# Per-tile hand-off of the mixed activations from attention to the output projection, and a new spread of the modulation row products over the attention loop

A Trainium2 kernel in raw Bass, reviewed for correctness before it was run.

## The reference

~~~python
import math
import jax, jax.numpy as jnp
from jax import lax
import numpy as np
D_MODEL = 1024
BATCH = 1
SEQ = 128
DEPTH = 2
DEC_BATCH = 1
DEC_SEQ = 512
PAST_LEN = 128
GRID_W = 64
H_A = 4
DQK_A = 64
DV_A = 128
QK_W_A = H_A * 2 * DQK_A
W_A = H_A * DV_A
G_B = 4
DG_B = 64
W_B = G_B * DG_B
CHUNK_B = 128
H_C = 4
DK_C = 64
DV_C = 64
WK_C = H_C * DK_C
W_C = H_C * DV_C
CHUNK_C = 64
MIX_W = W_A + W_B + W_C
OFF_QA = 0
OFF_KA = OFF_QA + QK_W_A
OFF_VA = OFF_KA + QK_W_A
OFF_UB = OFF_VA + W_A
OFF_VB = OFF_UB + W_B
OFF_IC = OFF_VB + W_B
OFF_FC = OFF_IC + W_C
OFF_QC = OFF_FC + 2 * WK_C
OFF_GC = OFF_QC + 2 * WK_C
N_IN = OFF_GC + W_C
Q_BLOCK = 128
ROPE_THETA = 10000.0
N_EXP = 16
N_GROUP = 4
EXP_PER_GROUP = N_EXP // N_GROUP
TOP_K = 2
GROUP_TOP = 2
D_FF_E = 512
MOE_BLOCK = 128
LN_EPS = 1e-5
ALPHA = (2 * DEPTH) ** 0.25
BETA = (8 * DEPTH) ** -0.25
kernel_name = 'hybrid_diffusion_step'
def layer_norm(x, g, b):
    xf = x.astype(jnp.float32)
    mu = xf.mean(-1, keepdims=True)
    var = jnp.square(xf - mu).mean(-1, keepdims=True)
    y = (xf - mu) * lax.rsqrt(var + LN_EPS)
    return (y * g.astype(jnp.float32) + b.astype(jnp.float32)).astype(x.dtype)
def rms_norm(x, g):
    xf = x.astype(jnp.float32)
    y = xf * lax.rsqrt(jnp.mean(xf * xf, -1, keepdims=True) + LN_EPS)
    return (y * g.astype(jnp.float32)).astype(x.dtype)
def ada_modulation(cond, w, b):
    m = jax.nn.silu(cond) @ w + b
    return m.reshape(cond.shape[0], 6, D_MODEL)
def modulate(x, shift, scale):
    return x * (1 + scale[:, None, :]) + shift[:, None, :]
def axial_rope(x):
    L = x.shape[1]
    rows_n = L // GRID_W
    row = jnp.repeat(jnp.arange(rows_n), GRID_W).astype(jnp.float32)
    col = jnp.tile(jnp.arange(GRID_W), rows_n).astype(jnp.float32)
    half = DQK_A // 2
    quarter = half // 2
    inv = ROPE_THETA ** (-jnp.arange(quarter, dtype=jnp.float32) / quarter)
    def rot(xp, pos):
        ang = pos[:, None] * inv
        cos = jnp.cos(ang)[None, :, None, None, :]
        sin = jnp.sin(ang)[None, :, None, None, :]
        x1, x2 = xp[..., :quarter], xp[..., quarter:]
        return jnp.concatenate([x1 * cos - x2 * sin, x2 * cos + x1 * sin], -1)
    out = jnp.concatenate([rot(x[..., :half], row), rot(x[..., half:], col)], -1)
    return out.astype(x.dtype)
def attn_split(proj):
    B, L = proj.shape[:2]
    q = proj[..., OFF_QA:OFF_QA + QK_W_A].reshape(B, L, H_A, 2, DQK_A)
    k = proj[..., OFF_KA:OFF_KA + QK_W_A].reshape(B, L, H_A, 2, DQK_A)
    v = proj[..., OFF_VA:OFF_VA + W_A].reshape(B, L, H_A, DV_A)
    return q, k, v
def diff_attention(q, k, v, lam):
    B, Lq = q.shape[:2]
    nb = Lq // Q_BLOCK
    qb = q.reshape(B, nb, Q_BLOCK, H_A, 2, DQK_A).swapaxes(0, 1)
    scale = DQK_A ** -0.5
    def one(qblk):
        s = jnp.einsum('bqhmd,bkhmd->bhmqk', qblk, k).astype(jnp.float32) * scale
        p = jax.nn.softmax(s, axis=-1)
        pd = p[:, :, 0] - lam * p[:, :, 1]
        return jnp.einsum('bhqk,bkhe->bqhe', pd.astype(v.dtype), v)
    o = lax.map(one, qb)
    return o.swapaxes(0, 1).reshape(B, Lq, H_A, DV_A)
def diff_attn_out(o, g, lam_init):
    B, L = o.shape[:2]
    return (rms_norm(o, g) * (1.0 - lam_init)).reshape(B, L, W_A)
def chunk_mlp(proj, ln_g, ln_b, w_s, b_s):
    B, L = proj.shape[:2]
    u = jax.nn.gelu(proj[..., OFF_UB:OFF_UB + W_B])
    v = layer_norm(jax.nn.gelu(proj[..., OFF_VB:OFF_VB + W_B]), ln_g, ln_b)
    vr = v.reshape(B, L // CHUNK_B, CHUNK_B, G_B, DG_B)
    mixed = jnp.einsum('gij,bnjgd->bnigd', w_s, vr) + b_s.T[None, None, :, :, None]
    return u * mixed.reshape(B, L, W_B)
def hgrn_lower_bounds(lb_logits):
    p = jax.nn.softmax(lb_logits.astype(jnp.float32), axis=1)
    cs = jnp.cumsum(p, axis=1)
    return cs - cs[:, :1]
def hgrn_scan(q, k, logf, i, s0):
    B, L = q.shape[:2]
    n = L // CHUNK_C
    def chunks(t):
        return t.astype(jnp.float32).reshape(B, n, CHUNK_C, *t.shape[2:]).swapaxes(0, 1)
    mask = jnp.tril(jnp.ones((CHUNK_C, CHUNK_C), bool))[None, :, :, None, None]
    def step(S, inp):
        qc, kc, gc, ic = inp
        b = jnp.cumsum(gc, axis=1)
        o_inter = jnp.einsum('bthd,bhde->bthe', qc * jnp.exp(b), S)
        diff = b[:, :, None] - b[:, None, :]
        dec = jnp.exp(jnp.where(mask, diff, -jnp.inf))
        a = jnp.einsum('bthd,bshd,btshd->bhts', qc, kc, dec)
        o_intra = jnp.einsum('bhts,bshe->bthe', a, ic)
        b_last = b[:, -1]
        S_new = jnp.exp(b_last)[..., None] * S + jnp.einsum(
            'bshd,bshe->bhde', kc * jnp.exp(b_last[:, None] - b), ic)
        return S_new, o_inter + o_intra
    s_fin, o = lax.scan(step, s0.astype(jnp.float32), (chunks(q), chunks(k), chunks(logf), chunks(i)))
    return o.swapaxes(0, 1).reshape(B, L, H_C, DV_C), s_fin
def hgrn_mixer(proj, lb, norm_g, s_fwd0, s_bwd0):
    B, L = proj.shape[:2]
    i = proj[..., OFF_IC:OFF_IC + W_C].reshape(B, L, H_C, DV_C)
    gate = proj[..., OFF_GC:OFF_GC + W_C]
    outs = []
    states = []
    for d, s0 in enumerate((s_fwd0, s_bwd0)):
        fpre = proj[..., OFF_FC + d * WK_C:OFF_FC + (d + 1) * WK_C].astype(jnp.float32)
        q = proj[..., OFF_QC + d * WK_C:OFF_QC + (d + 1) * WK_C].reshape(B, L, H_C, DK_C)
        f = lb[d] + (1.0 - lb[d]) * jax.nn.sigmoid(fpre)
        logf = jnp.log(f).reshape(B, L, H_C, DK_C)
        k = (1.0 - f).reshape(B, L, H_C, DK_C)
        ii = i
        if d == 1:
            q, k, logf, ii = jnp.flip(q, 1), jnp.flip(k, 1), jnp.flip(logf, 1), jnp.flip(ii, 1)
        o, s = hgrn_scan(q, k, logf, ii, s0)
        if d == 1:
            o = jnp.flip(o, 1)
        outs.append(o)
        states.append(s)
    o = rms_norm(outs[0] + outs[1], norm_g.reshape(H_C, DV_C)).astype(proj.dtype)
    o = o.reshape(B, L, W_C) * jax.nn.silu(gate)
    return o, jnp.stack(states, axis=1)
def moe_ffn(h, w_router, router_bias, wg, wu, wd):
    B, L, D = h.shape
    T = B * L
    xt = h.reshape(T, D)
    scores = jax.nn.sigmoid((xt @ w_router).astype(jnp.float32))
    sel = scores + router_bias.astype(jnp.float32)
    gscore = lax.top_k(sel.reshape(T, N_GROUP, EXP_PER_GROUP), GROUP_TOP)[0].sum(-1)
    gbest = jnp.argmax(gscore, axis=-1)
    in_grp = (jnp.arange(N_EXP) // EXP_PER_GROUP)[None, :] == gbest[:, None]
    _, eidx = lax.top_k(jnp.where(in_grp, sel, -jnp.inf), TOP_K)
    wsel = jnp.take_along_axis(scores, eidx, axis=-1)
    wsel = wsel / wsel.sum(-1, keepdims=True)
    A = T * TOP_K
    e_flat = eidx.reshape(-1)
    t_flat = jnp.repeat(jnp.arange(T, dtype=jnp.int32), TOP_K)
    w_flat = wsel.reshape(-1)
    order = jnp.argsort(e_flat)
    e_s, t_s, w_s = e_flat[order], t_flat[order], w_flat[order]
    counts = jax.ops.segment_sum(jnp.ones((A,), jnp.int32), e_flat, num_segments=N_EXP)
    starts = jnp.cumsum(counts) - counts
    pcounts = (counts + MOE_BLOCK - 1) // MOE_BLOCK * MOE_BLOCK
    pends = jnp.cumsum(pcounts)
    pstarts = pends - pcounts
    dest = pstarts[e_s] + jnp.arange(A, dtype=jnp.int32) - starts[e_s]
    n_blocks = (A + MOE_BLOCK - 1) // MOE_BLOCK + N_EXP
    n_rows = n_blocks * MOE_BLOCK
    row_tok = jnp.zeros((n_rows,), jnp.int32).at[dest].set(t_s)
    row_w = jnp.zeros((n_rows,), jnp.float32).at[dest].set(w_s)
    block_e = jnp.minimum(
        jnp.searchsorted(pends, jnp.arange(n_blocks, dtype=jnp.int32) * MOE_BLOCK, side='right'),
        N_EXP - 1)
    xb = xt[row_tok].reshape(n_blocks, MOE_BLOCK, D)
    def expert_block(args):
        xblk, e = args
        a = jax.nn.silu(xblk @ wg[e]) * (xblk @ wu[e])
        return a @ wd[e]
    yb = lax.map(expert_block, (xb, block_e)).reshape(n_rows, D)
    y = jax.ops.segment_sum(yb * row_w[:, None].astype(yb.dtype), row_tok, num_segments=T)
    return y.reshape(B, L, D)
def residual_ffn(x, m, mixed, w_out, ln_g, ln_b, w_router, router_bias, wg, wu, wd):
    x = layer_norm(ALPHA * x + m[:, 2][:, None, :] * (mixed @ w_out), ln_g[0], ln_b[0])
    h = modulate(x, m[:, 3], m[:, 4])
    y = moe_ffn(h, w_router, router_bias, wg, wu, wd)
    return layer_norm(ALPHA * x + m[:, 5][:, None, :] * y, ln_g[1], ln_b[1])
def setup_inputs(seed: int = 0) -> dict:
    key = jax.random.key(seed)
    ks = jax.random.split(key, 26)
    f32 = jnp.float32
    nrm = lambda k, s: jax.random.normal(k, s, f32)
    return {
        'x_prompt': nrm(ks[0], (BATCH, SEQ, D_MODEL)),
        'x_sample': nrm(ks[1], (DEC_BATCH, DEC_SEQ, D_MODEL)),
        'c': nrm(ks[2], (DEC_BATCH, D_MODEL)),
        'cache_k': nrm(ks[3], (DEC_BATCH, DEPTH, PAST_LEN, H_A, 2, DQK_A)),
        'cache_v': nrm(ks[4], (DEC_BATCH, DEPTH, PAST_LEN, H_A, DV_A)),
        'state_hgrn': 0.5 * nrm(ks[5], (DEC_BATCH, DEPTH, 2, H_C, DK_C, DV_C)),
        'c_ctx': nrm(ks[6], (D_MODEL,)),
        'w_ada': 0.5 * D_MODEL ** -0.5 * nrm(ks[7], (DEPTH, D_MODEL, 6 * D_MODEL)),
        'b_ada': 0.02 * nrm(ks[8], (DEPTH, 6 * D_MODEL)),
        'w_in': D_MODEL ** -0.5 * nrm(ks[9], (DEPTH, D_MODEL, N_IN)),
        'w_out': BETA * MIX_W ** -0.5 * nrm(ks[10], (DEPTH, MIX_W, D_MODEL)),
        'diff_lambda': 0.1 * nrm(ks[11], (DEPTH, 4, DQK_A)),
        'attn_norm_g': 1.0 + 0.02 * nrm(ks[12], (DEPTH, DV_A)),
        'mlp_ln_g': 1.0 + 0.02 * nrm(ks[13], (DEPTH, W_B)),
        'mlp_ln_b': 0.02 * nrm(ks[14], (DEPTH, W_B)),
        'w_spatial': CHUNK_B ** -0.5 * nrm(ks[15], (DEPTH, G_B, CHUNK_B, CHUNK_B)),
        'b_spatial': 1.0 + 0.02 * nrm(ks[16], (DEPTH, G_B, CHUNK_B)),
        'hgrn_lb': nrm(ks[17], (2, DEPTH, WK_C)),
        'hgrn_norm_g': 1.0 + 0.02 * nrm(ks[18], (DEPTH, W_C)),
        'ln_g': 1.0 + 0.02 * nrm(ks[19], (DEPTH, 2, D_MODEL)),
        'ln_b': 0.02 * nrm(ks[20], (DEPTH, 2, D_MODEL)),
        'w_router': D_MODEL ** -0.5 * nrm(ks[21], (D_MODEL, N_EXP)),
        'router_bias': 0.01 * nrm(ks[22], (N_EXP,)),
        'w_gate': D_MODEL ** -0.5 * nrm(ks[23], (DEPTH, N_EXP, D_MODEL, D_FF_E)),
        'w_up': D_MODEL ** -0.5 * nrm(ks[24], (DEPTH, N_EXP, D_MODEL, D_FF_E)),
        'w_down': BETA * D_FF_E ** -0.5 * nrm(ks[25], (DEPTH, N_EXP, D_FF_E, D_MODEL)),
    }
def reference(x_prompt, x_sample, c, cache_k, cache_v, state_hgrn, c_ctx, w_ada, b_ada, w_in, w_out,
              diff_lambda, attn_norm_g, mlp_ln_g, mlp_ln_b, w_spatial, b_spatial, hgrn_lb, hgrn_norm_g,
              ln_g, ln_b, w_router, router_bias, w_gate, w_up, w_down):
    lb_all = hgrn_lower_bounds(hgrn_lb)
    xp, xs = x_prompt, x_sample
    zero_state = jnp.zeros((xp.shape[0], H_C, DK_C, DV_C), jnp.float32)
    new_k, new_v, new_s = [], [], []
    for l in range(DEPTH):
        lam_init = 0.8 - 0.6 * math.exp(-0.3 * l)
        dl = diff_lambda[l].astype(jnp.float32)
        lam = jnp.exp(jnp.sum(dl[0] * dl[1])) - jnp.exp(jnp.sum(dl[2] * dl[3])) + lam_init
        m_p = ada_modulation(c_ctx[None, :], w_ada[l], b_ada[l])
        h = modulate(xp, m_p[:, 0], m_p[:, 1])
        proj = h @ w_in[l]
        q, k, v = attn_split(proj)
        o_a = diff_attn_out(diff_attention(q, k, v, lam), attn_norm_g[l], lam_init)
        o_b = chunk_mlp(proj, mlp_ln_g[l], mlp_ln_b[l], w_spatial[l], b_spatial[l])
        o_c, s_ctx = hgrn_mixer(proj, lb_all[:, l], hgrn_norm_g[l], zero_state, zero_state)
        mixed = jnp.concatenate([o_a.astype(proj.dtype), o_b, o_c], axis=-1)
        xp = residual_ffn(xp, m_p, mixed, w_out[l], ln_g[l], ln_b[l], w_router, router_bias,
                          w_gate[l], w_up[l], w_down[l])
        new_k.append(k)
        new_v.append(v)
        new_s.append(s_ctx.astype(xp.dtype))
        m_s = ada_modulation(c, w_ada[l], b_ada[l])
        h = modulate(xs, m_s[:, 0], m_s[:, 1])
        proj = h @ w_in[l]
        q, k, v = attn_split(proj)
        q, k = axial_rope(q), axial_rope(k)
        k_all = jnp.concatenate([cache_k[:, l].astype(k.dtype), k], axis=1)
        v_all = jnp.concatenate([cache_v[:, l].astype(v.dtype), v], axis=1)
        o_a = diff_attn_out(diff_attention(q, k_all, v_all, lam), attn_norm_g[l], lam_init)
        o_b = chunk_mlp(proj, mlp_ln_g[l], mlp_ln_b[l], w_spatial[l], b_spatial[l])
        o_c, _ = hgrn_mixer(proj, lb_all[:, l], hgrn_norm_g[l], state_hgrn[:, l, 0], state_hgrn[:, l, 1])
        mixed = jnp.concatenate([o_a.astype(proj.dtype), o_b, o_c], axis=-1)
        xs = residual_ffn(xs, m_s, mixed, w_out[l], ln_g[l], ln_b[l], w_router, router_bias,
                          w_gate[l], w_up[l], w_down[l])
    return (xp, xs, jnp.stack(new_k, axis=1), jnp.stack(new_v, axis=1), jnp.stack(new_s, axis=1))
_drawn_inputs = setup_inputs
def setup_inputs(seed=0):
    import zlib
    import numpy as np
    out = dict(_drawn_inputs(seed))
    spreads = {}
    factors = {'cache_k': 3.676,
     'cache_v': 3.416,
     'state_hgrn': 8.0,
     'diff_lambda': 5.68,
     'attn_norm_g': 30.709,
     'mlp_ln_g': 37.9,
     'mlp_ln_b': 39.354,
     'b_spatial': 37.042,
     'hgrn_norm_g': 40.309}
    for name, (base, spread) in spreads.items():
        noise = np.random.default_rng([zlib.crc32(name.encode()), seed]).standard_normal(out[name].shape)
        drawn = base * np.exp(spread * noise) if base else spread * noise
        out[name] = __import__('jax').numpy.asarray(drawn.astype(out[name].dtype))
    for name, factor in factors.items():
        out[name] = (out[name] * factor).astype(out[name].dtype)
    return out
~~~

## The kernel before

This version passed the check below.

Parts that the change does not touch are left out, as marked.

~~~python
import math
from contextlib import ExitStack
import concourse.bass as bass
from concourse import mybir
from concourse.alu_op_type import AluOpType as ALU
ACT = mybir.ActivationFunctionType
AXX = mybir.AxisListType.X
F32 = mybir.dt.float32
I32 = mybir.dt.int32
U8 = mybir.dt.uint8
P = 128
D = 1024
DEPTH = 2
NT = 5
T = NT * P
KD = D // P
NIN = 3584
HA = 4
DQ = 64
SCALE = DQ ** -0.5
HC = 4
JOBS = [0, 2, 1, 3]
UNITS = [
    *[[(n, 0, 0), (n + 1, 1, 1), (n + 2, 2, 2), (n + 3, 3, 4), (n + 4, 5, 6), (n + 5, 7, 8)] for n in (12, 18)],
    [(24, -1, -1)] + [(25, 0, 0), (26, 1, 2), (27, 3, 4), (28, 5, 6), (29, 7, 8)],
    [(30, 0, 0), (31, 1, 2), (32, 3, 4), (33, 5, 6), (34, 7, 8)]]
ORDER = ([(0, t) for t in range(NT)] + [(1, c) for c in range(5)] + [(2, 0), (2, 4)] + [(2, 2)] + [(3, t) for t in range(NT)]
         + [(2, 1)] + [(4, t) for t in range(NT)] + [(2, 3)] + [(5, t) for t in range(NT)] + [(6, t) for t in range(NT)])
AT = {u: n for n, u in enumerate(ORDER)}
SLOT_OF, USE_OF = [2, 0, 1, 2, 0, 2, 0, 1, 2], [1, 1, 1, 2, 2, 3, 3, 2, 4]
BEFORE = {3: (0, 4), 4: (1, 4), 5: (3, 4), 6: (4, 4), 7: (2, 3), 8: (5, 4)}
LEVELS = [64, 32, 16, 8, 4, 2, 1]
NL = len(LEVELS)
GB = 4
NE = 16
DFF = 512
OVB = 8
CAPS = [256, 256, 192, 192] + [128] * 6 + [64] * 6
BASES = [sum(CAPS[:i]) for i in range(NE)]
NBK = sum(CAPS) // P
NB = NBK + OVB
RUN = [(7, (4, 4)), (0, (0, 0)), (1, (0, 0)), (13, (10, 11)), (2, (1, 1)), (3, (1, 1)), (14, (12, 13)), (4, (2, 2)),
       (5, (2, 3)), (6, (3, 3)), (15, (14, 15)), (8, (5, 5)), (9, (6, 6)), (10, (7, 7)), (11, (8, 8)), (12, (9, 9))]
NSLOT = 8
def moe_matrices():
    order, last = [], {}
    for i, (_, who) in enumerate(RUN):
        new = [s for s in sorted(set(who)) if s not in last]
        order += [(s, j) for j in range(3) for s in new]
        for s in who:
            last[s] = i
    return order, last
MATS, LAST = moe_matrices()
MAT = {m: i for i, m in enumerate(MATS)}
NEG = 1e30
ALPHA = (2 * DEPTH) ** 0.25
EPS = 1e-5
W = 512
SLOT = KD * W
COLS = {"F": 2304, "Q": 2816, "I": 2048, "G": 3328, "UV": 1536, "VA": 1024, "KA": 512, "QA": 0}
N_PJ, N_PJA, N_PJV = 45, 35, 10
N_TR, N_VAR = 6 * NT, 2 + 3 * NT
SLABS = [3, 2]
BIAS2 = [64 * 3 + 96, 64 * 5 + 96]
HALVES = [range(n + (n + 1) // 5 - (n % 5 == 4), n + 1 + (n + 1) // 5) for n in range(20)]
def slab_end(s):
    return next(n for n in range(20) if HALVES[n][-1] >= 8 * s + 7)
C_ID, C_TRI, C_W4, C_W16, C_E128, C_IOTA, C_TOK, C_COS, C_SIN, C_SCAN, C_END = (
    0, 128, 384, 388, 404, 420, 548, 553, 809, 1065, 1710)
def nth(l, per, n):
    return l * per + n
def loadsA(l, j, uses):
    return l * (144, 128, 176)[j] + (16 + 16 * uses + (16 if j == 2 else 0))
def lam_init(l):
    return 0.8 - 0.6 * math.exp(-0.3 * l)
def build_program(nc, A):
    with ExitStack() as ctx:
        def sb(name, shape, dt=F32):
            return ctx.enter_context(nc.sbuf_tensor("sb_" + name, shape, dt))
        def sem(name):
            return ctx.enter_context(nc.semaphore(name))
        def dram(name, shape):
            return nc.dram_tensor(name, shape, F32, kind="Internal").ap()
        mod_dram = dram("mod_dram", [DEPTH, 2, 6 * D])
        tok_dram = dram("tok_dram", [T, D])
        x_dram = dram("x_dram", [T, D])
        exp_dram = dram("exp_dram", [NB * P, D])
        wA = sb("wA", [P, 3 * SLOT])
        x = sb("x", [P, NT, D])
        gate_mod = sb("gate_mod", [P, 2, D])
        cst = sb("cst", [P, C_END])
        masks = sb("masks", [P, 2 * NL + 1, P], U8)
        prm = sb("prm", [P, 1412])
        rw = sb("rw", [P, KD, NE])
        rbias = sb("rbias", [P, NE])
        condT = sb("condT", [P, KD, 2])
        condW = sb("condW", [P, KD, 32])
        small = sb("small", [P, 640])
        ismall = sb("ismall", [P, 80], I32)
        table = sb("table", [P, 2, NE])
        arena = sb("arena", [P, 28956])
        psum = ctx.enter_context(nc.psum_tensor("psum", [P, 4096], F32))
        ident = cst[:, C_ID:C_ID + P]
        def nat(u):
            return x[:, u % 5, (u // 5) * 512:(u // 5) * 512 + 512]
        ar = arena
        def view(off, n, pattern=None, **kw):
            v = ar[:, off:off + n]
            return v.rearrange(pattern, **kw) if pattern else v
        HG = 5120
        hT = view(0, 5120, "p (k t) -> p k t", k=KD)
        kf = view(HG, 2560, "p (c t) -> p c t", c=4)
        qf = view(HG + 2560, 2560, "p (c t) -> p c t", c=4)
        BW = NT * (P + 1)
        bsum = view(HG + 5120, 2 * BW, "p (s w j) -> p s w j", s=2, w=NT)
        bsum2 = view(HG + 5120, 2 * BW, "p (s w) -> p s w", s=2)
        gpad = view(HG + 7700, BW, "p (w j) -> p w j", w=NT)
        gpad2 = view(HG + 7700, BW)
        Qb = view(HG + 8345, 1280, "p (s t) -> p s t", s=2)
        Kb = view(HG + 9625, 1280, "p (s t) -> p s t", s=2)
        Eb = view(HG + 10905, 1280, "p (s t) -> p s t", s=2)
        KEn = view(HG + 12185, 640, "p (w d) -> p w d", w=NT)
        ATT = view(HG + 12825, 2560, "p (r h t) -> p r h t", r=2, h=2)
        AT2 = view(HG + 12825, 2560)
        S = view(HG + 15385, 1792, "p (r s e) -> p r s e", r=2, s=7)
# ... lines 126 to 134 left out
        ropeb = view(28700, 256)
        lnb = view(HG + 11264, 2048, "p (m d) -> p m d", m=2)
        lnb2 = view(8192, 2048, "p (m d) -> p m d", m=2)
        ig = view(22300, 2560, "p (t c) -> p t c", t=NT)
        oc = view(24860, 1280, "p (t c) -> p t c", t=NT)
        uv = view(26140, 2560, "p (t c) -> p t c", t=NT)
        shift2 = view(18432, 4096, "p (y m d) -> p y m d", y=2, m=2)
        hh = view(22528, 2048, "p (s d) -> p s d", s=2)
        hTt = view(24860, 1024, "p (k t) -> p k t", k=KD)
# ... lines 144 to 201 left out
        R = [view(26624 + 80 * i, 80, "p (t e) -> p t e", t=NT) for i in range(12)]
# ... lines 203 to 226 left out
        x_ready, x_spilled, x_back = sem("x_ready"), sem("x_spilled"), sem("x_back")
        m2_in, prm_in, ln1_in = sem("m2_in"), sem("prm_in"), sem("ln1_in")
        m34_in, m5_in, ln2_in, kv_in = sem("m34_in"), sem("m5_in"), sem("ln2_in"), sem("kv_in")
        h_ready, tr_done, tr_evac = sem("h_ready"), sem("tr_done"), sem("tr_evac")
        pj_done, pjA, pjV = sem("pj_done"), sem("pjA_evac"), sem("pjV_evac")
# ... lines 232 to 243 left out
        at_tr, at_evac, pv_done, oa_evac = sem("at_tr"), sem("at_evac"), sem("pv_done"), sem("oa_evac")
        mix_ready, x1_ready = sem("mix_ready"), sem("x1_ready")
        h_stored = [sem("h_stored0"), sem("h_stored1")]
        rt_mm, rt_score, m_ready, rank_mm = sem("rt_mm"), sem("rt_score"), sem("m_ready"), sem("rank_mm")
# ... lines 248 to 272 left out
        def down(l, e):
            return bass.AP(A["w_down"].tensor, (l * NE + e) * (D * DFF), [[D, P], [P * D, 4], [1, D]])
        def rows(name, off, n):
            return bass.AP(A[name].tensor, off, [[0, P], [1, n]])
        def mod_rows(l, m, n):
            return bass.AP(mod_dram.tensor, l * (12 * D) + m * D, [[0, P], [6 * D, 2], [1, n * D]])
        def moe_landed(l, m):
# ... lines 280 to 375 left out
        def _(pe):
# ... lines 377 to 390 left out
            for l in range(DEPTH):
# ... lines 392 to 563 left out
                pe.wait_ge(prm_in, nth(l, 96, 96))
                for t in range(NT):
                    for g in range(GB):
                        out = psum[:, 1536 + t * 256 + g * 64:1536 + t * 256 + g * 64 + 64]
                        mm = pe.matmul(out, wsT[:, g, :], uv[:, t, 256 + g * 64:256 + g * 64 + 64], start=True, stop=True)
                mm.then_inc(sp_mm, 1)
                def region(n):
                    return psum[:, (n % 2) * 1536:(n % 2) * 1536 + 1280]
                def keys(t):
                    return (640, 768, [5]) if t == 0 else (0, 640, list(range(5)))
                def scores(n):
                    t, h = n // 4, n % 4
                    k0, k1, _ = keys(t)
                    if n >= 2:
                        pe.wait_ge(at_evac, nth(l, 20, n - 1))
                    parts = ([(0, 0, P), (1, 0, P)] if t == 0 else
                             [(0, 512, 640), (0, 0, 512), (1, 384, 640), (1, 0, 384)])
                    for i, (m, a, b) in enumerate(parts):
                        r = slice(64 * m, 64 * m + 64)
                        if i == len(parts) - 1:
                            pe.wait_ge(sc_first, nth(l, 20, n + 1))
                        mm = pe.matmul(region(n)[:, m * 640 + a:m * 640 + b], qT[r, h, t * P:(t + 1) * P],
                                       kT[r, h, k0 + a:k0 + b], start=True, stop=True)
                        if i == 0:
                            mm.then_inc(sc_first, 1)
                    mm.then_inc(sc_done, 1)
                def probs_v(n):
                    t, h = n // 4, n % 4
                    pe.wait_ge(at_evac, nth(l, 20, n + 1))
                    if h == 0 and t:
                        pe.wait_ge(oa_evac, nth(l, NT, t))
                    vs = keys(t)[2]
                    for i, s_ in enumerate(vs):
                        mm = pe.matmul(bank(6)[:, h * P:(h + 1) * P], pdT[:, n % 2, i * P:(i + 1) * P],
                                       vv[s_][:, h * P:(h + 1) * P], start=i == 0, stop=i == len(vs) - 1)
                    mm.then_inc(pv_done, 1)
                pe.wait_ge(r_evac, nth(l, 10, 10))
                pe.wait_ge(kv_in, nth(l, 32, 32))
                pe.wait_ge(pjA, nth(l, N_PJA, N_PJA))
                pe.wait_ge(sp_used, l + 1)
                def row_products(h):
                    if h >= 8 * SLABS[l]:
                        return
                    n = h // 2
                    if h % 2 == 0:
                        pe.wait_ge(landed_h[n % 2], l * 96 + 16 * (n // 2 + 1))
                        if n % 4 == 0 and n:
                            pe.wait_ge(row_sum, nth(l, 3, n // 4))
                    mm = ada_products(pieces[n % 2], n % 4, 7, (h % 2,))
                    if h % 2:
                        mm.then_inc(row_mm, 1)
                scores(0)
                for n in range(20):
                    if n + 1 < 20:
                        scores(n + 1)
                    pe.wait_ge(pd_ready, nth(l, 20, n + 1))
                    for i in range(len(keys(n // 4)[2])):
                        mm = pe.transpose(region(n)[:, i * P:(i + 1) * P], pd[:, n % 2, i * P:(i + 1) * P], ident)
                    mm.then_inc(at_tr, 1)
                    if n:
                        probs_v(n - 1)
                    for h_ in HALVES[n]:
                        row_products(h_)
                probs_v(19)
                if l + 1 < DEPTH:
                    pe.wait_ge(row_sum, nth(l, 3, 3))
                    turn_modulation(mrow2[2], 5)
                pe.wait_ge(mix_ready, l + 1)
                for t in range(NT):
                    tile_transposes(NT + t, [oa[:, t, k * P:(k + 1) * P] for k in range(4)]
                                    + [uv[:, t, k * P:(k + 1) * P] for k in range(2)]
                                    + [oc[:, t, k * P:(k + 1) * P] for k in range(2)])
                landed(7)
                landed(8)
                pe.wait_ge(consts, 64)
                def router(t):
                    pe.wait_ge(h_ready, nth(l, NT, t + 1))
                    tile_transposes(2 * NT + t, [hh[:, t % 2, k * P:(k + 1) * P] for k in range(KD)])
                    pe.wait_ge(tr_evac, nth(l, N_TR, 4 * NT + 2 * t + 2))
                    for k in range(KD):
                        mm = pe.matmul(bank(3)[:, t * NE:(t + 1) * NE], hTt[:, k, :], rw[:, k, :],
                                       start=k == 0, stop=k == KD - 1)
                    mm.then_inc(rt_mm, 1)
                for t in range(NT):
                    pe.wait_ge(tr_evac, nth(l, N_TR, 2 * NT + 2 * t + 2))
                    for half in range(2):
                        n = 35 + 2 * t + half
                        if n >= 38:
                            bank_free(n)
                        w = s3(slotA(SLOT_OF[7 + half]))
                        for k in range(KD):
                            mm = pe.matmul(bank(n % 3), hT[:, k, t * P:(t + 1) * P], w[:, k, :],
                                           start=k == 0, stop=k == KD - 1)
                        mm.then_inc(pj_done, 1)
                    if t >= 2:
                        router(t - 2)
                router(NT - 2)
                router(NT - 1)
                pe.wait_ge(m_ready, l + 1)
                pe.matmul(bank(4)[:, 0:96], cst[:, C_TRI + P:C_TRI + 2 * P], before, start=True, stop=False)
                pe.matmul(bank(4)[:, 0:80], cst[:, C_TRI:C_TRI + P], chosen, start=False, stop=True).then_inc(rank_mm, 1)
                pe.wait_ge(at_ready, l + 1)
                for a in range(2 * NT):
                    mm = pe.matmul(bank(5)[:, 0:NB], at_row[:, a, :], at_block[:, a, :],
                                   start=a == 0, stop=a == 2 * NT - 1)
                mm.then_inc(id_mm, 1)
                def tokens_in(i):
                    p = i % 2
                    pe.wait_ge(xg_in[p], l * 128 + 16 * (i // 2 + 1))
                    if i:
                        pe.wait_ge(xT_evac, nth(l, NBK, i))
                    if i >= 2:
                        pe.wait_ge(aT_ready, nth(l, NBK, i - 1))
                    for k in range(KD):
                        mm = pe.transpose(psum[:, 3072 + k * P:3072 + (k + 1) * P], xg[p][:, k * P:(k + 1) * P], ident)
                    mm.then_inc(xT_done, 1)
                def product(out, act_T, i, j, kn, cs):
                    a, b = RUN[i][1]
                    parts = [(a, slice(0, P))] if a == b else [(a, slice(0, 64)), (b, slice(64, P))]
                    for s_, r in parts:
                        pe.wait_ge(*moe_landed(l, MAT[s_, j]))
                    for k in range(kn):
                        for s_, r in parts:
                            w = s3(moe_slots[MAT[s_, j] % NSLOT], kn)
                            mm = pe.matmul(out[r, :], act_T[:, k, r], w[:, k, cs], start=k == 0, stop=k == kn - 1)
                    return mm
                def hidden(i, j):
                    product(bank(2 * (i % 2) + j), xgT[i % 2], i, j, KD, slice(0, DFF)).then_inc((gate_done, up_done)[j], 1)
                def turn_hidden(i):
                    pe.wait_ge(a_ready, nth(l, NBK, i + 1))
                    if i + 1 < NBK:
                        pe.wait_ge(xT_evac, nth(l, NBK, i + 2))
                    for q in range(4):
                        mm = pe.transpose(bank(6)[:, q * P:(q + 1) * P], sg[i % 2][:, q * P:(q + 1) * P], ident)
                    mm.then_inc(aT_done, 1)
                def outputs(i):
                    pe.wait_ge(aT_ready, nth(l, NBK, i + 1))
                    for half, evac in enumerate((yA_evac, yB_evac)):
                        if i:
                            pe.wait_ge(evac, nth(l, NBK, i))
                        product(bank(4 + half), aT[i % 2], i, 2, 4, slice(half * W, (half + 1) * W)).then_inc(y_done, 1)
                tokens_in(0)
                for i in range(NBK):
                    pe.wait_ge(xT_evac, nth(l, NBK, i + 1))
                    hidden(i, 0)
                    if i + 1 < NBK:
                        tokens_in(i + 1)
                    hidden(i, 1)
                    if i:
                        outputs(i - 1)
# ... lines 714 to 753 left out
        def _(act):
# ... lines 755 to 757 left out
            act.dma_start(rw[:], A["w_router"].rearrange("(k p) e -> p k e", p=P)).then_inc(consts, 16)
            act.dma_start(rbias[:], rows("router_bias", 0, NE)).then_inc(consts, 16)
            act.dma_start(lbt, A["lbT"]).then_inc(consts, 16)
            act.dma_start(lamb, bass.AP(A["diff_lambda"].tensor, 0, [[0, P], [1, DEPTH * 256]])
# ... lines 762 to 771 left out
            for l in range(DEPTH):
                act.dma_start(ag, rows("attn_norm_g", l * 128, 128)).then_inc(prm_in, 16)
                act.dma_start(hg, rows("hgrn_norm_g", l * 256, 256)).then_inc(prm_in, 16)
                act.dma_start(mg, rows("mlp_ln_g", l * 256, 256)).then_inc(prm_in, 16)
                act.dma_start(mb, rows("mlp_ln_b", l * 256, 256)).then_inc(prm_in, 16)
                act.dma_start(wsT.rearrange("p g i -> p (g i)"), bass.AP(A["wsT"].tensor, l * (P * 512), [[512, P], [1, 512]])).then_inc(prm_in, 16)
                act.dma_start(bsT, bass.AP(A["bsT"].tensor, l * (P * 4), [[4, P], [1, 4]])).then_inc(prm_in, 16)
# ... lines 779 to 871 left out
                                dst = bass.AP(A["new_s"].tensor, l * 32768 + (dr * 16384 + (c - 2 + c - 2 + h) * 4096), [[64, 64], [1, 64]])
                                act.dma_start(dst, S[64 * h:64 * h + 64, dr, (1, 0)[dr], 64 * h:64 * h + 64]).then_inc(out_s, 16)
                act.wait_ge(o_mm, nth(l, 4, 4))
                act.dma_start(kT[:, :, 0:P], bass.AP(A["kcT"].tensor, l * 65536, [[512, P], [P, 4], [1, P]])).then_inc(kv_in, 16)
                for u in range(10):
                    act.wait_ge(r_tr, nth(l, 10, u + 1))
                    t = u % 5
                    if u < 5:
                        k0 = 640 if t == 0 else t * P
                        dst = kT[:, :, k0:k0 + P]
                    else:
                        dst = qT[:, :, t * P:(t + 1) * P]
                    act.activation(dst, bank(7 if u % 2 else 6).rearrange("p (h t) -> p h t", h=HA), ACT.Copy,
                                   scale=1.0 if u < 5 else SCALE).then_inc(r_evac, 1)
                for s_ in range(SLABS[l]):
                    for g in range(4):
                        r0 = 32 * g
                        if s_ == 2 and g < 2:
                            act.dma_start(mrow2[s_][r0:r0 + 2, :], ada_bias(3 * l + 1 + s_, g, 2)).then_inc(bias2_in, 16)
                            act.dma_start(mrow2[s_][r0 + 4:r0 + 32, :], ada_bias(3 * l + 1 + s_, g, 28)).then_inc(bias2_in, 16)
                            for m, nm in enumerate(("ln_g", "ln_b")):
                                act.dma_start(mrow2[s_][r0 + 2 + m:r0 + 3 + m, :],
                                              bass.AP(A[nm].tensor, l * 2048 + D + g * W, [[0, 1], [1, W]])).then_inc(bias2_in, 16)
                        else:
                            act.dma_start(mrow2[s_][r0:r0 + 32, :], ada_bias(3 * l + 1 + s_, g)).then_inc(bias2_in, 16)
                act.wait_ge(out_k, l * 16 + 16)
                act.dma_start(x[:], x_dram.rearrange("(t p) d -> p t d", p=P)).then_inc(x_back, 16)
                def exps(n):
                    nk = P if n < 4 else T
                    act.wait_ge(nm_ready, nth(l, 20, n + 1))
                    for m in range(2):
                        a = act.activation(Pb[:, n % 2, m, 0:nk], psum[:, (n % 2) * 1536 + m * 640:(n % 2) * 1536 + m * 640 + nk],
                                           ACT.Exp, bias=negm[:, 2 * n + m:2 * n + m + 1],
                                           accum_out=Z[:, 2 * n + m:2 * n + m + 1])
                    a.then_inc(p_ready, 1)
                def slab_out(s_):
                    act.wait_ge(row_sum, nth(l, 3, s_ + 1))
                    for g in range(4):
                        act.dma_start(mod_out_rows(3 * l + 1 + s_, g), mrow2[s_][32 * g:32 * g + 2, :]).then_inc(m25_out, 16)
                exps(0)
                for n in range(20):
                    nk = P if n < 4 else T
                    act.wait_ge(at_tr, nth(l, 20, n + 1))
                    if n >= 2:
                        act.wait_ge(pv_done, nth(l, 20, n - 1))
                    act.activation(pdT[:, n % 2, 0:nk], psum[:, (n % 2) * 1536:(n % 2) * 1536 + nk], ACT.Copy).then_inc(at_evac, 1)
                    if n + 1 < 20:
                        exps(n + 1)
                    for s_ in range(2):
                        if n == slab_end(s_) + 2:
                            slab_out(s_)
                act.wait_ge(m25_out, l * 128 + 128)
                act.wait_ge(pv_done, nth(l, 20, 20))
                act.wait_ge(out_v, l * 16 + 16)
                act.dma_start(gate_mod[:], mod_rows(l, 2, 1)).then_inc(m2_in, 16)
                act.wait_ge(mix_ready, l + 1)
                act.dma_start(lnb[:, 0, :], rows("ln_g", l * 2048, D)).then_inc(ln1_in, 16)
                act.dma_start(lnb[:, 1, :], rows("ln_b", l * 2048, D)).then_inc(ln1_in, 16)
                act.dma_start(shift2.rearrange("p y m d -> p y (m d)"), mod_rows(l, 3, 2)).then_inc(m34_in, 16)
                for t in range(NT):
                    tile_evac(NT + t, hT[:, :, t * P:(t + 1) * P])
                for t in range(NT):
                    act.wait_ge(h_ready, nth(l, NT, t + 1))
                    act.dma_start(tok_dram[t * P:(t + 1) * P, :], hh[:, t % 2, :]).then_inc(h_stored[t % 2], 16)
                    if t:
                        act.wait_ge(rt_mm, nth(l, NT, t))
                    tile_evac(2 * NT + t, hTt)
                act.wait_ge(x1_ready, l + 1)
                act.dma_start(gate_mod[:], mod_rows(l, 5, 1)).then_inc(m5_in, 16)
                act.wait_ge(rt_mm, nth(l, NT, NT))
                act.activation(score.rearrange("p t e -> p (t e)"), bank(3)[:, 0:80], ACT.Sigmoid).then_inc(rt_score, 1)
                def y_half(i):
                    act.wait_ge(y_done, nth(l, 2 * NBK, 2 * i + 2))
                    if i >= 2:
                        act.wait_ge(y_stored[i % 2], l * 128 + 16 * (i // 2))
                    act.activation(yb[i % 2][:, W:D], bank(5), ACT.Copy).then_inc(yB_evac, 1)
                def y_store(i):
                    act.wait_ge(yA_evac, nth(l, NBK, i + 1))
                    act.wait_ge(yB_evac, nth(l, NBK, i + 1))
                    act.dma_start(exp_dram[RUN[i][0] * P:(RUN[i][0] + 1) * P, :], yb[i % 2]).then_inc(y_stored[i % 2], 16)
                for i in range(NBK):
                    act.wait_ge(gate_done, nth(l, NBK, i + 1))
                    act.activation(sg[i % 2], bank(2 * (i % 2)), ACT.Silu).then_inc(sg_ready, 1)
                    if i == NBK - 1:
                        act.wait_ge(*moe_used(l, len(MATS) - 5))
                        for m in range(2):
                            act.dma_start(lnb2[:, m, :], rows(("ln_g", "ln_b")[m], l * 2048 + D, D)).then_inc(ln2_in, 16)
                    if i:
                        y_half(i - 1)
                    act.wait_ge(aT_done, nth(l, NBK, i + 1))
                    act.activation(aT[i % 2], bank(6).rearrange("p (k t) -> p k t", k=4), ACT.Copy).then_inc(aT_ready, 1)
                    if i:
                        y_store(i - 1)
                y_half(NBK - 1)
                y_store(NBK - 1)
                until(act, y_stored[0], l * 128 + 128)
                until(act, pos_ready, l + 1)
                nov = act.value_load(novi[0:1, :], min_val=0, max_val=OVB)
                with act.Fori(0, OVB) as j:
                    with act.If(nov > j):
                        act.wait_ge(ov_pe, l * (6 * OVB) + j * 6 + 7)
                        act.activation(xgT[0], psum[:, 3072:4096].rearrange("p (k t) -> p k t", k=KD), ACT.Copy).then_inc(ov_act, 1)
                        act.wait_ge(ov_pe, l * (6 * OVB) + j * 6 + 8)
                        act.activation(sg[0], bank(0), ACT.Silu).then_inc(ov_act, 1)
                        act.wait_ge(ov_pe, l * (6 * OVB) + j * 6 + 10)
                        act.activation(aT[0], bank(6).rearrange("p (k t) -> p k t", k=4), ACT.Copy).then_inc(ov_act, 1)
                        act.wait_ge(ov_pe, l * (6 * OVB) + j * 6 + 12)
                        until(act, ov_st, l * (16 * OVB) + j * 16 + 16)
                        act.activation(yb[0], psum[:, 2048:3072], ACT.Copy).then_inc(ov_act, 1)
                        act.wait_ge(ov_act, l * (4 * OVB) + j * 4 + 4)
                        act.dma_start(bass.AP(exp_dram.tensor, j * (P * D) + NBK * P * D, [[D, P], [1, D]]), yb[0]).then_inc(ov_st, 16)
                    with act.Else():
                        until(act, ov_st, l * (16 * OVB) + j * 16 + 16)
                        act.drain()
                        act.sem_inc(ov_act, 4)
                        act.sem_inc(ov_st, 16)
                for t in range(NT):
# ... lines 989 to 1105 left out
        def _(v):
# ... lines 1107 to 1160 left out
            for l in range(DEPTH):
# ... lines 1162 to 1309 left out
                v.wait_ge(rstd_ready, nth(l, N_VAR, 2))
                tt(oc4, oc4, rs.unsqueeze(2).to_broadcast([P, 20, 64]))
                dr_()
                tt(oc, oc, hg.unsqueeze(1).to_broadcast([P, NT, 256]))
                dr_()
                tt(oc, oc, ig[:, :, 256:512])
                def maxima(n):
                    nk = P if n < 4 else T
                    v.wait_ge(sc_done, nth(l, 20, n + 1))
                    c0 = (n % 2) * 1536
                    v.tensor_reduce(negm[:, 2 * n:2 * n + 2], psum[:, c0:c0 + 1280].rearrange("p (m k) -> p m k", m=2)[:, :, 0:nk],
                                    AXX, ALU.max, negate=True).then_inc(nm_ready, 1)
                sqa = view(HG + 13824 + 2560, 512)
                def heads(ap):
                    return ap.rearrange("p (h e) -> p h e", h=HA)
                def rms_normalised(t):
                    v.wait_ge(rstd_ready, nth(l, N_VAR, 3 + t))
                    tt(heads(oa[:, t, :]), heads(oa[:, t, :]), rsa[:, 4 * t:4 * t + 4].unsqueeze(2).to_broadcast([P, HA, P]))
                    dr_()
                    return tt(heads(oa[:, t, :]), heads(oa[:, t, :]), ag.unsqueeze(1).to_broadcast([P, HA, P]))
                dr_()
                maxima(0)
                v.wait_ge(bias2_in, BIAS2[l])
                for n in range(20):
                    nk = P if n < 4 else T
                    v.wait_ge(p_ready, nth(l, 20, n + 1))
                    v.reciprocal(rZ[:, 2 * n:2 * n + 2], Z[:, 2 * n:2 * n + 2])
                    dr_()
                    stt(cc[:, n:n + 1], Z[:, 2 * n:2 * n + 1], lamn_l, rZ[:, 2 * n + 1:2 * n + 2], ALU.mult, ALU.mult)
                    dr_()
                    if n >= 2:
                        v.wait_ge(at_tr, nth(l, 20, n - 1))
                    stt(pd[:, n % 2, 0:nk], Pb[:, n % 2, 1, 0:nk], cc[:, n:n + 1], Pb[:, n % 2, 0, 0:nk],
                        ALU.mult, ALU.add).then_inc(pd_ready, 1)
                    if n + 1 < 20:
                        maxima(n + 1)
                    for s_ in range(SLABS[l]):
                        if n == min(slab_end(s_) + 1, 19):
                            v.wait_ge(row_mm, nth(l, 12, 4 * (s_ + 1)))
                            tt(mrow2[s_], mrow2[s_], bank(7), ALU.add).then_inc(row_sum, 1)
                    if n % 4 == 0 and n or n == 19:
                        t = n // 4 - (n < 19)
                        until(v, pv_done, nth(l, 20, 4 * t + 4))
                        rz0 = rZ[:, 8 * t:8 * t + 8].rearrange("p (h m) -> p h m", h=HA)[:, :, 0:1]
                        dr_()
                        tt(heads(oa[:, t, :]), heads(bank(6)), rz0.to_broadcast([P, HA, P])).then_inc(oa_evac, 1)
                        dr_()
                        tt(sqa, oa[:, t, :], oa[:, t, :])
                        dr_()
                        v.tensor_reduce(msa[:, 4 * t:4 * t + 4], heads(sqa), AXX, ALU.add)
                        dr_()
                        ts(msa[:, 4 * t:4 * t + 4], msa[:, 4 * t:4 * t + 4], 1.0 / P, EPS)
                        dr_()
                        v.sem_inc(var_ready, 1)
                    if n % 4 == 1 and n > 4:
                        rms_normalised(n // 4 - 1)
                rms_normalised(NT - 1).then_inc(mix_ready, 1)
                if l + 1 < DEPTH:
                    v.wait_ge(mod_tr, l + 2)
                    gcol, bcol = [columns(5)[:, 0, r].unsqueeze(1).to_broadcast([P, 2, 2, 4]) for r in (2, 3)]
                    ts(mc[:, 1], columns(5)[:, 1, 0:2], 1.0, None, ALU.add)
                    dr_()
                    tt(mc[:, 0], mc[:, 1], bcol)
                    dr_()
                    tt(mc[:, 0], mc[:, 0], columns(5)[:, 0, 0:2], ALU.add)
                    tt(mc[:, 1], mc[:, 1], gcol)
                    dr_()
                    v.sem_inc(modc_ready, 1)
                def variance(t):
                    dr_()
                    v.bn_aggr(mv[:, t, :], stats[:, t, :, :].rearrange("p s f -> p (s f)"))
                    dr_()
                    ts(mv[:, t, 1:2], mv[:, t, 1:2], EPS, None, ALU.add)
                    dr_()
                    v.sem_inc(var_ready, 1)
                def normalised(n, t):
                    v.wait_ge(rstd_ready, nth(l, N_VAR, n + t))
                    ts(x[:, t, :], x[:, t, :], mv[:, t, 0:1], rstd[:, t:t + 1], ALU.subtract, ALU.mult)
                    dr_()
                    return tt(x[:, t, :], x[:, t, :], lnb[:, 0, :])
                def moe_input(t):
                    normalised(3 + NT, t)
                    dr_()
                    tt(x[:, t, :], x[:, t, :], lnb[:, 1, :], ALU.add)
                    dr_()
                    if t >= 2:
                        v.wait_ge(tr_done, nth(l, N_TR, 4 * NT + 2 * (t - 1)))
                        v.wait_ge(h_stored[t % 2], (l * 48 if t % 2 == 0 else l * 32) + 16 * (t // 2))
                    modulated(hh[:, t % 2, :], t, shift2).then_inc(h_ready, 1)
                until(v, x_back, l * 16 + 16)
                until(v, m2_in, l * 16 + 16)
                for t in range(NT):
                    y = 0 if t == 0 else 1
                    for half in range(2):
                        n = 35 + 2 * t + half
                        cs = slice(half * W, (half + 1) * W)
                        dr_()
                        v.wait_ge(pj_done, nth(l, N_PJ, n + 1))
                        tt(x1t[half], bank(n % 3), gate_mod[:, y, cs]).then_inc(pjV, 1)
                        dr_()
                        stt(x[:, t, cs], x[:, t, cs], ALPHA, x1t[half], ALU.mult, ALU.add)
                        dr_()
                        v.bn_stats(stats[:, t, half, :], x[:, t, cs])
                    variance(t)
                    if t == 0:
                        until(v, ln1_in, l * 32 + 32)
                        until(v, m34_in, l * 16 + 16)
                    else:
                        moe_input(t - 1)
                moe_input(NT - 1)
                dr_()
# ... lines 1421 to 1655 left out
def kernel(**inputs):
# ... lines 1657 to 1663 left out
    arrays = {
# ... lines 1665 to 1670 left out
        "lbT": g["hgrn_lb"].reshape(2, DEPTH, 2, P).transpose(3, 1, 0, 2).reshape(P, DEPTH, 4),
        "hgrn_norm_g": g["hgrn_norm_g"], "ln_g": g["ln_g"], "ln_b": g["ln_b"],
        "w_router": g["w_router"], "router_bias": g["router_bias"],
        "w_gate": g["w_gate"], "w_up": g["w_up"], "w_down": g["w_down"],
# ... lines 1675 to 1681 left out
    A = {}
    for name in arrays:
        arrays[name] = np.ascontiguousarray(arrays[name])
        A[name] = nc.dram_tensor(name, list(arrays[name].shape), mb.dt.from_np(arrays[name].dtype), kind="ExternalInput").ap()
    for name, shape in outs.items():
        A[name] = nc.dram_tensor(name, list(shape), mb.dt.float32, kind="ExternalOutput").ap()
# ... lines 1688 to 1694 left out
~~~

## The change

The change keeps the tensor engine busy around the ends of the attention loop. Four of the 24 half-piece modulation products move ahead of the first wait for probabilities, and the others follow one per step with two in the last. `mix_ready` now counts tiles instead of layers, so transposes and output projection of early token tiles can start while the vector engine still normalises the last one. The loads of the layer-norm rows and of shift/scale move behind the first two evacuations and wait for all five tiles.

~~~diff
--- before.py
+++ after.py
@@ -61,9 +61,9 @@
 N_PJ, N_PJA, N_PJV = 45, 35, 10
 N_TR, N_VAR = 6 * NT, 2 + 3 * NT
 SLABS = [3, 2]
 BIAS2 = [64 * 3 + 96, 64 * 5 + 96]
-HALVES = [range(n + (n + 1) // 5 - (n % 5 == 4), n + 1 + (n + 1) // 5) for n in range(20)]
+HALVES = [range(4)] + [range(n + 3, n + 4) for n in range(1, 19)] + [range(22, 24)]
 def slab_end(s):
     return next(n for n in range(20) if HALVES[n][-1] >= 8 * s + 7)
 C_ID, C_TRI, C_W4, C_W16, C_E128, C_IOTA, C_TOK, C_COS, C_SIN, C_SCAN, C_END = (
     0, 128, 384, 388, 404, 420, 548, 553, 809, 1065, 1710)
@@ -615,25 +615,31 @@
                 scores(0)
                 for n in range(20):
                     if n + 1 < 20:
                         scores(n + 1)
+                    if n == 0:
+                        for h_ in HALVES[0]:
+                            row_products(h_)
                     pe.wait_ge(pd_ready, nth(l, 20, n + 1))
                     for i in range(len(keys(n // 4)[2])):
                         mm = pe.transpose(region(n)[:, i * P:(i + 1) * P], pd[:, n % 2, i * P:(i + 1) * P], ident)
                     mm.then_inc(at_tr, 1)
                     if n:
                         probs_v(n - 1)
-                    for h_ in HALVES[n]:
-                        row_products(h_)
+                    if n:
+                        for h_ in HALVES[n]:
+                            row_products(h_)
                 probs_v(19)
                 if l + 1 < DEPTH:
                     pe.wait_ge(row_sum, nth(l, 3, 3))
                     turn_modulation(mrow2[2], 5)
-                pe.wait_ge(mix_ready, l + 1)
-                for t in range(NT):
+                def turn_mixed(t):
+                    pe.wait_ge(mix_ready, nth(l, NT, t + 1))
                     tile_transposes(NT + t, [oa[:, t, k * P:(k + 1) * P] for k in range(4)]
                                     + [uv[:, t, k * P:(k + 1) * P] for k in range(2)]
                                     + [oc[:, t, k * P:(k + 1) * P] for k in range(2)])
+                turn_mixed(0)
+                turn_mixed(1)
                 landed(7)
                 landed(8)
                 pe.wait_ge(consts, 64)
                 def router(t):
@@ -654,8 +660,10 @@
                         for k in range(KD):
                             mm = pe.matmul(bank(n % 3), hT[:, k, t * P:(t + 1) * P], w[:, k, :],
                                            start=k == 0, stop=k == KD - 1)
                         mm.then_inc(pj_done, 1)
+                    for t_ in ([2], [3, 4], [], [], [])[t]:
+                        turn_mixed(t_)
                     if t >= 2:
                         router(t - 2)
                 router(NT - 2)
                 router(NT - 1)
@@ -923,14 +931,15 @@
                 act.wait_ge(m25_out, l * 128 + 128)
                 act.wait_ge(pv_done, nth(l, 20, 20))
                 act.wait_ge(out_v, l * 16 + 16)
                 act.dma_start(gate_mod[:], mod_rows(l, 2, 1)).then_inc(m2_in, 16)
-                act.wait_ge(mix_ready, l + 1)
-                act.dma_start(lnb[:, 0, :], rows("ln_g", l * 2048, D)).then_inc(ln1_in, 16)
-                act.dma_start(lnb[:, 1, :], rows("ln_b", l * 2048, D)).then_inc(ln1_in, 16)
-                act.dma_start(shift2.rearrange("p y m d -> p y (m d)"), mod_rows(l, 3, 2)).then_inc(m34_in, 16)
                 for t in range(NT):
                     tile_evac(NT + t, hT[:, :, t * P:(t + 1) * P])
+                    if t == 1:
+                        act.wait_ge(mix_ready, nth(l, NT, NT))
+                        act.dma_start(lnb[:, 0, :], rows("ln_g", l * 2048, D)).then_inc(ln1_in, 16)
+                        act.dma_start(lnb[:, 1, :], rows("ln_b", l * 2048, D)).then_inc(ln1_in, 16)
+                        act.dma_start(shift2.rearrange("p y m d -> p y (m d)"), mod_rows(l, 3, 2)).then_inc(m34_in, 16)
                 for t in range(NT):
                     act.wait_ge(h_ready, nth(l, NT, t + 1))
                     act.dma_start(tok_dram[t * P:(t + 1) * P, :], hh[:, t % 2, :]).then_inc(h_stored[t % 2], 16)
                     if t:
@@ -1361,9 +1370,9 @@
                         ts(msa[:, 4 * t:4 * t + 4], msa[:, 4 * t:4 * t + 4], 1.0 / P, EPS)
                         dr_()
                         v.sem_inc(var_ready, 1)
                     if n % 4 == 1 and n > 4:
-                        rms_normalised(n // 4 - 1)
+                        rms_normalised(n // 4 - 1).then_inc(mix_ready, 1)
                 rms_normalised(NT - 1).then_inc(mix_ready, 1)
                 if l + 1 < DEPTH:
                     v.wait_ge(mod_tr, l + 2)
                     gcol, bcol = [columns(5)[:, 0, r].unsqueeze(1).to_broadcast([P, 2, 2, 4]) for r in (2, 3)]
~~~

## The check

The check is the build for the chip, then a run in the instruction-level simulator with its race detector on. The run must end, and the outputs must be finite and agree with the reference within bounds. The ways it can end:

A. it passes
B. a data race: two accesses to the same memory (SBUF, PSUM or DRAM) that nothing orders, a PSUM bank conflict among them
C. a semaphore race: a wait that different increments can meet, or an increment or clear that is not ordered with a wait and can change what the wait sees
D. deadlock or hang: instructions wait on each other for ever, whether the build finds the cycle, the simulator stops, or the run times out
E. NaN or inf turns up in an output or on the way
F. wrong values: finite, but they differ from the reference by more than the check allows
G. a read of memory that was never written or still holds another tile's data, or an access out of bounds
H. the build refuses the kernel: no space, an operand or instruction that the hardware rules do not allow, or a check of the builder such as low-precision accumulation
I. the chip stops the program with an error

## The review, before the run

**Row products.** `HALVES` is now 0..3, then one each for n=1..18 (4..21), then 22 and 23. That is 24 halves, each once and in order. `slab_end` becomes 4, 12, 19.
- Slab 0: half 7 runs at PE n=4. DVE waits `row_mm` 4 at n=5. PE's half 8, also at n=5, waits `row_sum` 1. Before that sum DVE needs `sc_done` 7, and `scores(6)` precedes the wait. No cycle.
- Slab 1: half 15 at n=12, sum at n=13, half 16 at n=13. Same shape.
- Slab 2: half 23 at n=19, sum at n=19, before the `pv_done` wait. Safe.
- `slab_out` at n=6 and 14 follows sums made at n=5 and 13. Safe.
- Layer 1 stops at half 16, and the 12 and 3 counts per layer are unchanged.
- Bank 7 written before `pd_ready`: `r_evac` 10 has already freed it. The pieces are guarded by `landed_h`. Their loads are not shown.

**Counts of `mix_ready`.** Increments come at n=5, 9, 13, 17 and after the loop, so five per layer. All come from DVE in order, and `nth(l, NT, t + 1)` matches. Both visible waiters are converted. A leftover `l + 1` wait in an omitted part would now pass too early.

**Order of the tail.** PE turns tiles 0 and 1, projects 0, turns 2, projects 1, turns 3 and 4, then projects 2 and calls `router(0)`. ACT evacuates in the same tile order. Its `mix_ready` 5 wait depends only on DVE finishing attention, so no cycle appears. `bank_free(38)` needs DVE to consume product 35, which needs `x_back` and `m2_in`.

**SBUF reuse.** `hTt` overlaps `oc`, but every mixed transpose precedes the first router transpose. `lnb` and `shift2` are loaded after `mix_ready` 5 and `pv_done` 20. `hh[0]` is written after product 38 and `hh[1]` after product 40, behind the turns issued earlier. `x1t` is now written while tiles 2 to 4 may still be unturned, and its address is not shown.

**PSUM bank 6: the least trusted place.** `probs_v` accumulates all four heads of a token tile in `bank(6)`. DVE reads it with `tt(heads(oa[:, t, :]), heads(bank(6)), ...).then_inc(oa_evac, 1)`. For tile 4 this happens at n=19, after `pv_done` 20.

PE's only `oa_evac` wait is inside `probs_v`, for `h == 0 and t`, so it reaches at most 4 per layer. Reuse of bank 6 after the fifth read was formerly ordered by `pe.wait_ge(mix_ready, l + 1)`, signalled after tile 4's normalisation.

Now `turn_mixed(0)` waits only for `nth(l, NT, 1)`, met since DVE's n=5. After `probs_v(19)`, layer 1 has nothing else to wait for. Layer 0 waits `row_sum` 3, which DVE signals before the bank 6 read.

The banks of `tile_transposes` are in an omitted part, but use narrows them. Projection holds 0–2 through `bank(n % 3)`, and router scores persist in 3. `columns(5)` appears to be bank 5 and is read by DVE while the old mixed transposes ran. Two half-tile buffers therefore almost surely sit in 6 and 7, the pair that the rope and token transposes also use. An internal `tr_evac` wait concerns earlier transposes, not attention output.

Tile 0's transposes would then overwrite bank 6 while DVE is about to read, or is reading, tile 4's output. The Trainium skill's PSUM page says the hardware does not arbitrate two engines on the same bank and quadrant, and that the access must be semaphore-guarded. The race detector should report PE write against DVE read. A wait on `oa_evac` at `nth(l, NT, NT)` before `turn_mixed(0)` would close it.

**Numerics.** Arithmetic and accumulation order are unchanged.

Chances: A 19%, B 70%, C 2%, D 4%, E 1%, F 3%, G 1%, H 0%, I 0%.

Forecast: B.

## The result

The version failed with a data race.

~~~text
PsumBankConflict: PSUM bank conflict (core 0): DVE READ(psum) and the earlier PE WRITE(psum) both use PSUM bank 6, partitions 0-31, and nothing orders them: the earlier instruction is PE instruction #1248 and engine DVE is only synchronized with PE instructions through #1240. Two engines may not access one 2048-byte PSUM bank within the same 32-partition quadrant at the same time, reads included and whether or not their bytes overlap (here partitions 0-127 on PE and 0-127 on DVE): the bank is one single-ported RAM per partition and the hardware does not arbitrate. On trn2 the NEFF runs to completion and NRT reports TRAINIUM_NC_ERROR_TYPE_PSUM_COLLISION (NRT_EXEC_COMPLETED_WITH_ERR, code 1004), a colliding read can return corrupted data and a colliding Activation or DVE write is mostly dropped; measured for every pairing of a PE write, an Activation read or write and a DVE read or write in one block, clean across quadrants and across banks. Order the two with a semaphore wait, or put them on different banks. (neuron-cc's scheduler fences such pairs, in a pass concourse does not run; Tile serializes the accesses to each PSUM bank.)
Prior Instruction I-3510 :  PE Matmult out=[dt.float32@psum_set+3456:[[4096, 128], [1, 128]]] in=[dt.float32@sb_cst_set:[[1710, 128], [1, 128]], dt.float32@sb_arena_set+14208:[[28956, 128], [1, 128]]] start_tensor_calc=True stop_tensor_calc=True is_transpose=True tile_size=(128, 128) tile_position=(0, 0)  update:S[tr_done]++1
Current Instruction I-11075 : DVE TensorTensor out=[dt.float32@sb_arena_set+15872:[[28956, 128], [1, 512]]] in=[dt.float32@psum_set+3072:[[4096, 128], [1, 512]], dt.float32@sb_small_set+341:[[640, 128], [2, 4], [0, 128]]] op=AluOpType.mult  update:S[oa_evac]++1
~~~

## The repair

A later version passed the same check. Against the failing version:

~~~diff
--- before.py
+++ after.py
@@ -631,18 +631,20 @@
                 probs_v(19)
                 if l + 1 < DEPTH:
                     pe.wait_ge(row_sum, nth(l, 3, 3))
                     turn_modulation(mrow2[2], 5)
                 def turn_mixed(t):
                     pe.wait_ge(mix_ready, nth(l, NT, t + 1))
                     tile_transposes(NT + t, [oa[:, t, k * P:(k + 1) * P] for k in range(4)]
                                     + [uv[:, t, k * P:(k + 1) * P] for k in range(2)]
                                     + [oc[:, t, k * P:(k + 1) * P] for k in range(2)])
+                pe.wait_ge(oa_evac, nth(l, NT, NT))
+                pe.wait_ge(row_sum, nth(l, 3, SLABS[l]))
                 turn_mixed(0)
                 turn_mixed(1)
                 landed(7)
                 landed(8)
                 pe.wait_ge(consts, 64)
                 def router(t):
                     pe.wait_ge(h_ready, nth(l, NT, t + 1))
                     tile_transposes(2 * NT + t, [hh[:, t % 2, k * P:(k + 1) * P] for k in range(KD)])
                     pe.wait_ge(tr_evac, nth(l, N_TR, 4 * NT + 2 * t + 2))
~~~

## Why

**Where the bank is shared.** `probs_v` accumulates the four heads of a token tile in `bank(6)[:, h * P:(h + 1) * P]`. DVE empties that bank with `tt(heads(oa[:, t, :]), heads(bank(6)), rz0.to_broadcast([P, HA, P])).then_inc(oa_evac, 1)`. For tile 4 this read comes at n = 19, after `until(v, pv_done, nth(l, 20, 4 * t + 4))`, which is the twentieth `pv_done` of the layer.

**What ordered the reuse before.** PE waited `pe.wait_ge(mix_ready, l + 1)` before any mixed transpose. The single increment came from `rms_normalised(NT - 1)`, which DVE issues after its loop and so after the tile 4 read. The wait was about `oa`, but it also protected bank 6.

**What the change removed.** `rms_normalised(n // 4 - 1).then_inc(mix_ready, 1)` now fires at n = 5, 9, 13 and 17 as well. `turn_mixed(0)` waits for `nth(l, NT, 1)`, which DVE met at n = 5.

PE's only wait on `oa_evac` in the code shown is in `probs_v`, under `if h == 0 and t`. Its last value is four per layer, so the fifth read is never waited for. Layer 0 also waits for `row_sum` 3, but DVE makes that sum earlier in its n = 19 step than the bank 6 read.

**The message, counted out.**
- The PE write goes to column 3456 = 3072 + 384, the fourth 128-column slice of bank 6.
- Its input is arena column 14208 = 13824 + 384, the fourth slice of an `oa` tile that starts at 13824.
- The DVE output starts at 15872 = 13824 + 4 × 512, four tiles later.
- `oa` has five tiles, so PE is turning tile 0 while DVE is emptying tile 4.

"only synchronized with PE instructions through #1240" fits DVE's wait on `pv_done`, the last PE event it waits for before this read. The transpose, #1248, lies beyond it.

PE's write is the earlier of the two in the simulator. In that order it replaces head 3's columns of tile 4's attention output before DVE reads them.

**The repair.** `pe.wait_ge(oa_evac, nth(l, NT, NT))` before `turn_mixed(0)` is the cure. The fifth increment is attached to the very instruction that reads bank 6, so no mixed transpose can start before that read completes. This is a true ordering and does not merely silence the check. PE still need not wait for tile 4's squares and normalisation before turning tile 0, so part of the intended overlap remains.

`pe.wait_ge(row_sum, nth(l, 3, SLABS[l]))` concerns bank 7, which DVE reads in `tt(mrow2[s_], mrow2[s_], bank(7), ALU.add)`. By the code it adds no ordering.
- In layer 0 PE already waits for the same value, 3.
- In layer 1 the last sum is at DVE's n = 13. The fourth `oa_evac`, for which `probs_v(16)` waits, comes from n = 16, later on the same engine.

No run of a version with only the first wait is shown.

**Not involved.** The new `HALVES`, the early row products and the moved ACT loads play no part in this race. Slab 2 was summed at n = 19 before the change too.

**Not settled.** The message does not name the layer. By the waits printed, layer 0 already has the hazard, unless `turn_modulation` itself waits for later DVE work.

## On a chip

Yes, depending on timing. By the Trainium skill's PSUM page and the tool's own message, two engines on one bank and quadrant at the same time raise a collision error with status 1004, and the reader mostly gets wrong data. By the code, if the transposes land first without overlapping in time, DVE scales tile 0's transposed values in place of tile 4's attention output.

## The review in hindsight

The review named the bank, the two tiles, the lost ordering and the letter. The deciding step was to ask what else the old layer-wide wait had ordered: "Reuse of bank 6 after the fifth read was formerly ordered by `pe.wait_ge(mix_ready, l + 1)`". It then counted PE's own `oa_evac` waits, which "reaches at most 4 per layer", and saw that `row_sum` 3 precedes the bank 6 read. Its proposed wait is the first line of the repair.

The bank of the transposes was inferred by elimination, and the message confirms bank 6.

One gap remains. Having placed the two buffers "in 6 and 7", the review closed only bank 6 and did not check the transposes against DVE's read of `bank(7)`. The code does close that one: layer 0 waits for `row_sum` 3, layer 1's last sum is at n = 13, and `probs_v(16)` waits for an `oa_evac` that DVE signals at n = 16.

## What to carry to other kernels

When one wait for a whole phase is split into a count per tile, list everything the old wait ordered besides the data it was named for, above all PSUM banks that the waiting engine writes next. For each such bank find the last access by each other engine and count whether any wait left on the writer reaches that access's increment. A wait placed only at the start of the next accumulation does not cover the last one. Guard PSUM reuse by bank with the increment on the reading instruction itself or on a later compute instruction of the same engine.
